# A change to a kernel

A Trainium2 kernel in Tile. Each change is traced through the code before it is run; then its result is given, and at the end why.

## The inputs

From the reference program:

~~~python
D_MODEL = 1024
BATCH = 1
SEQ = 1024
DEPTH = 1
HEAD_DIM = 64
MLA_HEADS = 8
MLA_Q_RANK = 256
MLA_KV_RANK = 128
MLA_NOPE_DIM = 64
MLA_ROPE_DIM = 32
MLA_V_DIM = HEAD_DIM
ROPE_THETA = 10000.0
DIL_HEADS = 8
DIL_PAIRS = ((128, 1), (512, 4), (2048, 16))
DIL_BLOCK = 128
DIL_WIDTH = DIL_HEADS * HEAD_DIM
MLA_WIDTH = MLA_HEADS * MLA_V_DIM
MIX_WIDTH = MLA_WIDTH + DIL_WIDTH
IN_SPLITS = (MLA_Q_RANK, MLA_KV_RANK, MLA_ROPE_DIM, DIL_WIDTH, DIL_WIDTH, DIL_WIDTH)
IN_WIDTH = sum(IN_SPLITS)
D_FF = 2816
CONV_WIDTH = 3
Q_BLOCK = 128
DN_ALPHA = (2.0 * DEPTH) ** 0.25
DN_BETA = (8.0 * DEPTH) ** -0.25
LN_EPS = 1e-5
RMS_EPS = 1e-6
kernel_name = "hybrid_mla_dilated_swa_convffn_deepnorm"
_drawn_inputs = setup_inputs
def setup_inputs(seed: int = 0) -> dict:
    key = jax.random.key(seed)
    ks = jax.random.split(key, 17)
    f32 = jnp.float32
    x = jax.random.normal(ks[0], (BATCH, SEQ, D_MODEL), f32)
    col_scale = jnp.concatenate([jnp.ones((IN_WIDTH - DIL_WIDTH,), f32),
                                 jnp.full((DIL_WIDTH,), DN_BETA, f32)])
    w_in = jax.random.normal(ks[1], (D_MODEL, IN_WIDTH), f32) * D_MODEL ** -0.5 * col_scale
    g_cq = 1.0 + 0.02 * jax.random.normal(ks[2], (MLA_Q_RANK,), f32)
    g_ckv = 1.0 + 0.02 * jax.random.normal(ks[3], (MLA_KV_RANK,), f32)
    w_uq = jax.random.normal(ks[4], (MLA_Q_RANK, MLA_HEADS, MLA_NOPE_DIM + MLA_ROPE_DIM), f32) * MLA_Q_RANK ** -0.5
    w_uk = jax.random.normal(ks[5], (MLA_KV_RANK, MLA_HEADS, MLA_NOPE_DIM), f32) * MLA_KV_RANK ** -0.5
    w_uv = jax.random.normal(ks[6], (MLA_KV_RANK, MLA_HEADS, MLA_V_DIM), f32) * MLA_KV_RANK ** -0.5 * DN_BETA
    w_o = jax.random.normal(ks[7], (MIX_WIDTH, D_MODEL), f32) * MIX_WIDTH ** -0.5 * DN_BETA
    ln1_g = 1.0 + 0.02 * jax.random.normal(ks[8], (D_MODEL,), f32)
    ln1_b = 0.02 * jax.random.normal(ks[9], (D_MODEL,), f32)
    w_up = jax.random.normal(ks[10], (D_MODEL, 2 * D_FF), f32) * D_MODEL ** -0.5 * DN_BETA
    conv_w = jax.random.normal(ks[11], (CONV_WIDTH, 2 * D_FF), f32) * CONV_WIDTH ** -0.5
    conv_b = 0.01 * jax.random.normal(ks[12], (2 * D_FF,), f32)
    w_down = jax.random.normal(ks[13], (D_FF, D_MODEL), f32) * D_FF ** -0.5 * DN_BETA
    ln2_g = 1.0 + 0.02 * jax.random.normal(ks[14], (D_MODEL,), f32)
    ln2_b = 0.02 * jax.random.normal(ks[15], (D_MODEL,), f32)
    return {"x": x, "w_in": w_in, "g_cq": g_cq, "g_ckv": g_ckv, "w_uq": w_uq,
            "w_uk": w_uk, "w_uv": w_uv, "w_o": w_o, "ln1_g": ln1_g, "ln1_b": ln1_b,
            "w_up": w_up, "conv_w": conv_w, "conv_b": conv_b, "w_down": w_down,
            "ln2_g": ln2_g, "ln2_b": ln2_b}
def setup_inputs(seed=0):
    import zlib
    import numpy as np
    out = dict(_drawn_inputs(seed))
    spreads = {}
    factors = {'g_cq': 8.0,
     'g_ckv': 8.0,
     'ln1_g': 8.418,
     'ln1_b': 8.096,
     'conv_b': 27.479,
     'ln2_g': 23.723,
     'ln2_b': 23.681}
    for name, (base, spread) in spreads.items():
        noise = np.random.default_rng([zlib.crc32(name.encode()), seed]).standard_normal(out[name].shape)
        drawn = base * np.exp(spread * noise) if base else spread * noise
        out[name] = __import__('jax').numpy.asarray(drawn.astype(out[name].dtype))
    for name, factor in factors.items():
        out[name] = (out[name] * factor).astype(out[name].dtype)
    return out
~~~

## The kernel

This version passes the check below. Lines that stand in the diff are not repeated here, as marked.

~~~python
import math
from contextlib import ExitStack
import numpy as np
import concourse.bass as bass
from concourse import mybir
F32 = mybir.dt.float32
I32 = mybir.dt.int32
F32R = mybir.dt.float32r
AF = mybir.ActivationFunctionType
ALU = mybir.AluOpType
S = 1024
DM = 1024
NT = S // 128
KT = DM // 128
FF = 2816
NF = FF // 128
HEADS = 8
ALPHA = 2.0 ** 0.25
LN_EPS = 1e-5
# ... lines 20 to 44 stand in the diff
            return ps.tile([128, 1024], F32, tag="S", bufs=2, name=name)
        def pT(name):
            return ps.tile([128, 512], F32, tag="T", bufs=2, name=name)
        def pO(name):
            return ps.tile([128, 512], F32, tag="O", bufs=1, name=name)
        def pM(name):
            return ps.tile([128, 512], F32, tag="M", bufs=1, name=name)
# ... lines 52 to 62 stand in the diff
            nc.tensor.matmul(acc, a[0], b[0], start=first, stop=False)
# ... lines 64 to 72 stand in the diff
            nc.vector.tensor_scalar(yi, yi, -1.0, float(0x5F3759DF), op0=ALU.mult, op1=ALU.add)
            for i in range(3):
                eng.tensor_tensor(t, y, y, op=ALU.mult)
                eng.tensor_tensor(t, t, x, op=ALU.mult)
                eng.tensor_scalar(t, t, -0.5, 1.5, op0=ALU.mult, op1=ALU.add)
# ... lines 78 to 83 stand in the diff
        nc.sync.dma_start(cws, cw)
        oT = [dram.tile([8, 128, 256], F32, name=f"oT{j}") for j in range(4)]
        x1d = [dram.tile([128, DM], F32, name=f"x1d{t}") for t in range(NT)]
        def attention(pair, par, passes, table, scale, vt):
            for j in range(4):
                P = []
                for qb in (2 * j, 2 * j + 1):
                    W = (qb + 1) * 128
                    sc = pS("sc")
                    n = 1 if W <= 512 else 2
                    w = W // n
                    for i, (Q, K) in enumerate(passes):
                        for c in range(n):
                            nc.tensor.matmul(sc[:, c * 512:c * 512 + w], Q[:, qb * 128:qb * 128 + 128],
                                             K[:, c * w:c * w + w], start=(i == 0), stop=(i == len(passes) - 1))
# ... lines 99 to 105 stand in the diff
                    nc.scalar.activation(p[:, :W].rearrange("p (a b) -> p a b", a=n), scv, AF.Exp,
# ... lines 107 to 113 stand in the diff
                for b in range(j + 1):
                    T = pT("T")
                    n = 0
                    plan = []
                    for kb in (2 * b, 2 * b + 1):
                        qs = [q for q in range(2) if 2 * j + q >= kb]
                        plan.append((kb, n, qs))
                        for q in qs:
                            nc.tensor.transpose(T[:, n:n + 128], P[q][:, kb * 128:kb * 128 + 128], ident)
                            n += 128
                    ph = half("ph", "ph")
                    pl = half("pl", "pl")
                    split(ph[:, :n], pl[:, :n], T[:, :n])
                    for kb, o, qs in plan:
                        w = 128 * len(qs)
                        dst = acc[:, 256 - w:256]
                        last = kb == 2 * j + 1
                        nc.tensor.matmul(dst, vt(kb), ph[:, o:o + w], start=(kb == 0), stop=False)
# ... lines 132 to 138 stand in the diff
                yield
        def run(gen):
            for _ in gen:
                pass
        def chain(*gens):
            for g in gens:
                yield from g
        def weave(main, fill, per):
            for _ in main:
                for _ in range(per):
                    if next(fill, 0) == 0:
                        break
            for _ in fill:
                pass
        dq = {}
        def evac_qk(pair, which, g, acc):
            c = slice(g * 512, g * 512 + 512)
            for par in range(2):
                key = (2 * pair + par, which)
                if key not in dq:
                    dq[key] = big(f"d{which}", (128, 1024), F32R)
                t = dq[key]
                a = slice(64 * par, 64 * par + 64)
                b = slice(64 - 64 * par, 128 - 64 * par)
                nc.scalar.activation(t[a, c], acc[a, :], AF.Copy)
                nc.vector.tensor_tensor(t[b, c], acc[a, :], t[a, c].bitcast(F32), op=ALU.subtract)
        def swap_q(head):
            t = dq[(head, 0)]
            u = big("dqs", (128, 1024), F32R)
            nc.gpsimd.dma_start(u[0:64, :], t[64:128, :])
            nc.gpsimd.dma_start(u[64:128, :], t[0:64, :])
            dq[(head, 2)] = u
        xh, xl = [], []
        def load_x(kt):
            r = raw("x_r")
            nc.sync.dma_start(r, xT[kt * 128:kt * 128 + 128, :])
            h, l = big("xh", dt=F32R), big("xl", dt=F32R)
            split(h, l, r)
            xh.append(h)
            xl.append(l)
        def x3(kt, s):
            return xh[kt][:, s], xl[kt][:, s]
        def load_slab(i):
            return load_split("wqk", wqk[i], (128, KT, 128))
        def w3(wt, kt):
            return wt[0][:, kt, :], wt[1][:, kt, :]
        def in_qk(pair):
            for which in range(2):
                wt = load_slab(2 * pair + which)
                for g in range(2):
                    acc = pM("acc_qk")
                    for kt in range(KT):
                        mm3(acc, w3(wt, kt), x3(kt, slice(g * 512, g * 512 + 512)), kt == 0, kt == KT - 1)
                        if kt % 2:
                            yield 1
                    evac_qk(pair, which, g, acc)
                if which == 0:
                    for par in range(2):
                        swap_q(2 * pair + par)
        w0 = load_slab(0)
        load_x(0)
        w1 = load_slab(1)
        accs = [pS("acc_q0"), pS("acc_k0")]
        for kt in range(KT):
            if kt + 1 < KT:
                load_x(kt + 1)
            for which, wt in enumerate((w0, w1)):
                for g in range(2):
                    s = slice(g * 512, g * 512 + 512)
                    mm3(accs[which][:, s], w3(wt, kt), x3(kt, s), kt == 0, kt == KT - 1)
        for which in range(2):
            for g in range(2):
                evac_qk(0, which, g, accs[which][:, g * 512:g * 512 + 512])
            if which == 0:
                for par in range(2):
                    swap_q(par)
        def evac_v(vts, t, acc):
            for pr in range(4):
                a = acc[:, pr * 128:pr * 128 + 128].rearrange("p (h e) -> p h e", h=2)
                o = vts[pr][t // 4][:, t % 4]
                nc.scalar.activation(o[:, :, 0:64], a, AF.Copy)
# ... lines 220 to 226 stand in the diff
            for kt in range(KT):
                wt = wvs[kt // 2]
                mm3(acc, x3(kt, slice(t * 128, t * 128 + 128)), w3(wt, kt % 2), kt == 0, kt == KT - 1)
# ... lines 230 to 290 stand in the diff
            weave(chain(dil_head(2 * pr), dil_head(2 * pr + 1)), fill, 1)
        mask = big("mask")
        nc.sync.dma_start(mask, mask_d)
        cs = []
        for i, d in enumerate((cse_d, cso_d)):
# ... lines 296 to 304 stand in the diff
            acc = pT("acc_vm")
            s = slice(t * 128, t * 128 + 128)
            mm3(acc, (ckv[0][:, s], ckv[1][:, s]), (uv[0], uv[1]), True, True)
            evac_v(vm, t, acc)
        def mla_k(pr):
            c = slice(pr * 128, pr * 128 + 128)
            for g in range(2):
                s = slice(g * 512, g * 512 + 512)
                acc = pM("acc_k")
                mm3(acc, (uk[0][:, c], uk[1][:, c]), (ckv[0][:, s], ckv[1][:, s]), True, True)
                split(KE[0][0:64, s], KE[1][0:64, s], acc[0:64, :])
                split(KO[0][64:128, s], KO[1][64:128, s], acc[64:128, :])
        def mla_q(h):
            c = slice(h * 128, h * 128 + 128)
            qh, ql = big("qh", dt=F32R), big("ql", dt=F32R)
            qf = tt("qf")
            for g in range(2):
                s = slice(g * 512, g * 512 + 512)
                acc = pM("acc_q")
                for b in range(2):
                    mm3(acc, (uq[b][0][:, c], uq[b][1][:, c]), (cT[b][0][:, s], cT[b][1][:, s]), b == 0, b == 1)
                nc.vector.tensor_tensor(qf[:, s], acc, cs[h % 2][:, s], op=ALU.mult)
                split(qh[:, s], ql[:, s], qf[:, s])
            return qh, ql
        qn = mla_q(0)
        wos = []
        for h in range(HEADS):
            qh, ql = qn
            K = KO if h % 2 else KE
            if h % 2 == 0:
                mla_k(h // 2)
            if h + 1 < HEADS:
# ... lines 337 to 348 stand in the diff
                t = big("lnv")
                nc.sync.dma_start(t, lnv[2 * i + k:2 * i + k + 1, :].to_broadcast([128, DM]))
                r.append(t)
            return r
        ln1 = load_ln(0)
        def layer_norm(hx, gb):
            st = small.tile([128, 2, 6], F32, tag="st", name="st")
            for c in range(2):
                nc.vector.bn_stats(st[:, c, :], hx[:, c * 512:c * 512 + 512])
            mv = small.tile([128, 2], F32, tag="mv", name="mv")
            nc.vector.bn_aggr(mv, st)
            rs = small.tile([128, 1], F32, tag="rs1", name="rs1")
            rsqrt(nc.vector, rs, mv[:, 1:2], 1, LN_EPS)
            nc.vector.tensor_scalar(hx, hx, mv[:, 0:1], rs, op0=ALU.subtract, op1=ALU.mult)
            nc.vector.tensor_tensor(hx, hx, gb[0], op=ALU.mult)
            nc.vector.tensor_tensor(hx, hx, gb[1], op=ALU.add)
        x1T = [[(big("x1h", (128, 2, 512), F32R), big("x1l", (128, 2, 512), F32R)) for _ in range(4)]
               for _ in range(2)]
# ... lines 367 to 373 stand in the diff
            acc = pS("acc_o")
            for pr in range(8):
                for c in range(2):
                    s = slice(c * 512, c * 512 + 512)
                    mm3(acc[:, s], (oh[:, pr, :], ol[:, pr, :]), (wos[pr][0][:, s], wos[pr][1][:, s]),
                        pr == 0, pr == 7)
            hx = pt("hx")
            for c in range(2):
                s = slice(c * 512, c * 512 + 512)
                nc.vector.scalar_tensor_tensor(hx[:, s], xr[:, s], ALPHA, acc[:, s], op0=ALU.mult, op1=ALU.add)
            layer_norm(hx, ln1)
            nc.sync.dma_start(x1d[t], hx)
            g, tq = t // 4, t % 4
            for c in range(2):
                T = pT("Tx")
                for i in range(4):
                    nc.tensor.transpose(T[:, i * 128:i * 128 + 128],
                                        hx[:, (4 * c + i) * 128:(4 * c + i) * 128 + 128], ident)
                for kp in range(2):
                    h, l = x1T[g][2 * c + kp]
                    src = T[:, kp * 256:kp * 256 + 256].rearrange("p (a b) -> p a b", a=2)
                    split(h[:, :, tq * 128:tq * 128 + 128], l[:, :, tq * 128:tq * 128 + 128], src)
        act = []
        def up(i):
            wt = load_split("wup", wup[i], (128, KT, 128))
            acc = pS("acc_u")
            for g in range(2):
                for kt in range(KT):
                    h, l = x1T[g][kt // 2]
                    mm3(acc[:, g * 512:g * 512 + 512], w3(wt, kt), (h[:, kt % 2, :], l[:, kt % 2, :]),
                        kt == 0, kt == KT - 1)
            y = pt("y")
            nc.scalar.activation(y, acc, AF.Identity, scale=cws[:, i, 2:3], bias=cws[:, i, 3:4])
            nc.vector.scalar_tensor_tensor(y[:, 1:], acc[:, :S - 1], cws[:, i, 1:2], y[:, 1:],
                                           op0=ALU.mult, op1=ALU.add)
            nc.vector.scalar_tensor_tensor(y[:, 2:], acc[:, :S - 2], cws[:, i, 0:1], y[:, 2:],
                                           op0=ALU.mult, op1=ALU.add)
            return y
        for f in range(NF):
# ... lines 413 to 451 stand in the diff
    d = (np.arange(128)[:, None] + 896 - np.arange(1024)[None, :]).astype(np.float64)
    c = (((d >= 0) & (d <= 128)).astype(np.float64) + ((d >= 0) & (d <= 512) & (d % 4 == 0))
         + ((d >= 0) & (d % 16 == 0)))
    lnc = np.log(np.where(c > 0, c, 1.0))
    dtab = np.stack([np.where(c > 0, 8.0 * (lnc - 2.0 ** -(h + 1) * d), NEG) for h in range(8)]).astype(f)
    mask = np.where(d >= 0, 0.0, NEG).astype(f)
    freqs = (10000.0 ** (-(np.arange(16) / 16.0))).astype(f)
# ... lines 459 to 469 stand in the diff
    x, w_in, w_uq = A(x)[0], A(w_in), A(w_uq)
    def slab(w):
        return w.reshape(KT, 128, w.shape[1]).transpose(1, 0, 2)
    qk = []
    for pr in range(4):
# ... lines 475 to 482 stand in the diff
        w = w_uq[:, h]
        rope = np.concatenate([w[:, 64:96], w[:, 80:96], w[:, 64:80]], axis=1)
        uq.append(np.concatenate([w[:, :64], rope] if h % 2 == 0 else [rope, w[:, :64]], axis=1))
    wuq = np.concatenate(uq, axis=1).reshape(2, 128, 1024)
    lnv = np.stack([A(ln1_g), A(ln1_b), A(ln2_g), A(ln2_b)])
    w_up = A(w_up)
    wup, cwl = [], []
    cwb = np.concatenate([A(conv_w), A(conv_b)[None]], axis=0)
    for f in range(NF):
        for b in (0, FF):
            c = slice(b + 128 * f, b + 128 * f + 128)
# ... lines 494 to 505 stand in the diff
    from concourse.bass_utils import run_bass_kernel_spmd as _run
    nc = _bacc.Bacc("TRN2", target_bir_lowering=False, num_devices=1)
    arrays, args = {}, []
    for name, a in zip(_NAMES, _lay_out(**inputs)):
        a = np.ascontiguousarray(a)
        arrays[f"in_{name}"] = a
        args.append(nc.dram_tensor(f"in_{name}", a.shape, mybir.dt.from_np(a.dtype), kind="ExternalInput").ap())
    args.append(nc.dram_tensor("out_0", (1, S, DM), F32, kind="ExternalOutput").ap())
    with _tile.TileContext(nc) as tc:
        layer_kernel(tc, *args[:-1], args[-1].rearrange("b s d -> (b s) d"))
    r = _run(nc, [arrays], core_ids=[0])
    return r.results[0]["out_0"]
~~~

## The check

Each version is built for the chip and then run in the instruction-level simulator with its race detector on. The run must end, and the outputs must be finite and agree with the reference within bounds. A version can fail by a data race, a semaphore race, a deadlock, NaN or inf, wrong values, a read of memory that it has not written, or a refusal by the build. The simulator fills memory that was never written with NaN and refuses most reads of bytes that still belong to an earlier tile. Tile gives a tile its slot at its first write; tiles of one tag take their slots in the order in which the code first writes them, while other ready work may be reordered; a deadlock over slots is found when the kernel is built.

## Change 1, to the kernel above

~~~diff
--- before.py
+++ after.py
@@ -20,25 +20,27 @@
 RMS_EPS = 1e-6
 NEG = -1.0e30
 def layer_kernel(tc, xT, xn, wqk, wv, wc, gc, wuq, wuk, wuv, wo, lnv, wup, cw, wdn,
-                 ident_d, dtab_d, mask_d, cse_d, cso_d, csn_d, out):
+                 ident_d, dtab_d, mask_d, cse_d, cso_d, krt_d, out):
     nc = tc.nc
     ctx = ExitStack()
     with ctx:
         ec = ctx.enter_context
         const = ec(tc.tile_pool(name="const", bufs=1))
-        k4 = ec(tc.tile_pool(name="k4", bufs=40))
+        k4 = ec(tc.tile_pool(name="k4", bufs=36))
         rot = ec(tc.tile_pool(name="rot", bufs=2))
-        small = ec(tc.tile_pool(name="small", bufs=8))
+        small = ec(tc.tile_pool(name="small", bufs=5))
         ps = ec(tc.tile_pool(name="ps", bufs=1, space=bass.MemoryType.PSUM))
         dram = ec(tc.tile_pool(name="dram", bufs=1, space=bass.MemoryType.DRAM))
         def big(name, shape=(128, 1024), dt=F32):
             return k4.tile(list(shape), dt, tag="k4", name=name)
         def raw(name, shape=(128, 1024)):
-            return rot.tile(list(shape), F32, tag="raw", bufs=2, name=name)
+            return rot.tile(list(shape), F32, tag="raw", bufs=3, name=name)
         def pt(name, shape=(128, 1024), dt=F32):
             return rot.tile(list(shape), dt, tag="P", bufs=3, name=name)
         def tt(name, shape=(128, 1024), dt=F32):
             return rot.tile(list(shape), dt, tag="T", bufs=2, name=name)
+        def wt_tile(name, shape, dt=F32R):
+            return rot.tile(list(shape), dt, tag="w", bufs=4, name=name)
         def half(name, tag, shape=(128, 512), dt=F32R):
             return rot.tile(list(shape), dt, tag=tag, bufs=2, name=name)
         def pS(name):
@@ -52,11 +54,11 @@
         def split(hi, lo, src):
             nc.scalar.activation(hi, src, AF.Copy)
             nc.vector.tensor_tensor(lo, src, hi.bitcast(F32), op=ALU.subtract)
-        def load_split(name, src, shape):
+        def load_split(name, src, shape, alloc=wt_tile):
             r = raw(name + "_r", shape)
             nc.sync.dma_start(r, src)
-            hi = big(name + "_h", shape, F32R)
-            lo = big(name + "_l", shape, F32R)
+            hi = alloc(name + "_h", shape, dt=F32R)
+            lo = alloc(name + "_l", shape, dt=F32R)
             split(hi, lo, r)
             return hi, lo
         def mm3(acc, a, b, first, last):
@@ -64,9 +66,9 @@
             nc.tensor.matmul(acc, a[0], b[1], start=False, stop=False)
             nc.tensor.matmul(acc, a[1], b[0], start=False, stop=last)
         def rsqrt(eng, out, v, n, eps):
-            x = small.tile([128, n], F32, tag="rx", bufs=4, name="rx")
-            y = small.tile([128, n], F32, tag="ry", bufs=4, name="ry")
-            t = small.tile([128, n], F32, tag="rt", bufs=4, name="rt")
+            x = small.tile([128, n], F32, tag="rx", bufs=2, name="rx")
+            y = small.tile([128, n], F32, tag="ry", bufs=2, name="ry")
+            t = small.tile([128, n], F32, tag="rt", bufs=2, name="rt")
             nc.vector.tensor_scalar(x, v, eps, None, op0=ALU.add)
             yi = y.bitcast(I32)
             nc.vector.tensor_scalar(yi, x.bitcast(I32), 1, None, op0=ALU.logical_shift_right)
@@ -78,6 +80,8 @@
                 eng.tensor_tensor(out if i == 2 else y, y, t, op=ALU.mult)
         ident = const.tile([128, 128], F32, name="ident")
         nc.sync.dma_start(ident, ident_d)
+        ones = const.tile([128, 128], F32, name="ones")
+        nc.gpsimd.memset(ones, 1.0)
         gcs = const.tile([128, 3], F32, name="gcs")
         nc.sync.dma_start(gcs, gc)
         cws = const.tile([128, 2 * NF, 4], F32, name="cws")
@@ -99,7 +103,7 @@
                     scv = sc.rearrange("p (a b) -> p a b", a=2)[:, :n, :w]
                     tv = table[:, 1024 - W:1024].rearrange("p (a b) -> p a b", a=n)
                     m = small.tile([128, 1], F32, tag="m", name="m")
-                    nc.vector.tensor_tensor_reduce(out=scv, in0=scv, in1=tv, scale=-scale, scalar=3.0e38,
+                    nc.vector.tensor_tensor_reduce(out=scv, in0=scv, in1=tv, scale=scale(qb), scalar=3.0e38,
                                                    op0=ALU.add, op1=ALU.min, accum_out=m)
                     p = pt("p")
                     den = small.tile([128, 1], F32, tag="den", name="den")
@@ -107,7 +111,7 @@
                                          bias=m, scale=-1.0, accum_out=den)
                     rden = small.tile([128, 1], F32, tag="rden", name="rden")
                     nc.vector.reciprocal(rden, den)
-                    nc.gpsimd.tensor_scalar(p[:, :W], p[:, :W], rden, None, op0=ALU.mult)
+                    nc.gpsimd.tensor_scalar(p[:, :W], p[:, :W], rden, 1.0, op0=ALU.mult, op1=ALU.mult)
                     P.append(p)
                     yield
                 acc = pO("acc")
@@ -132,7 +136,7 @@
                         nc.tensor.matmul(dst, vt(kb), pl[:, o:o + w], start=False, stop=last)
                 bot = small.tile([64, 256], F32, tag="bot", bufs=2, name="bot")
                 nc.scalar.activation(bot, acc[64:128, :256], AF.Copy)
-                o = small.tile([128, 256], F32, tag="o", bufs=3, name="o")
+                o = small.tile([128, 256], F32, tag="o", bufs=2, name="o")
                 r = slice(64 * par, 64 * par + 64)
                 nc.vector.tensor_tensor(o[r], acc[0:64, :256], bot, op=ALU.add)
                 nc.sync.dma_start(oT[j][pair, r, :], o[r])
@@ -220,7 +224,7 @@
                 nc.vector.tensor_tensor(o[:, :, 64:128], a, o[:, :, 0:64].bitcast(F32), op=ALU.subtract)
         def v_tiles(name):
             return [[big(name, (128, 4, 2, 128), F32R) for _ in range(2)] for _ in range(4)]
-        wvs = [load_split("wv", wv[i], (128, 2, 512)) for i in range(4)]
+        wvs = [load_split("wv", wv[i], (128, 2, 512), big) for i in range(4)]
         vd = v_tiles("vd")
         for t in range(NT):
             acc = pT("acc_v")
@@ -230,61 +234,79 @@
             evac_v(vd, t, acc)
         cT = {}
         KE, KO = {}, {}
+        rs = const.tile([128, 16], F32, name="rs")
+        rq = const.tile([128, 8], F32, name="rq")
         def in_c():
-            wcs = [load_split("wc", wc[i], (128, 2, 448)) for i in range(4)]
-            csn = half("csn", "ph", (128, NT, 64), F32)
-            nc.sync.dma_start(csn, csn_d)
-            for b in range(3):
+            ms = const.tile([128, 3, 8], F32, name="ms")
+            for b in range(2):
                 cT[b] = (big("cTh", dt=F32R), big("cTl", dt=F32R))
-            for i in range(2):
-                KE[i] = big("KE", dt=F32R)
-                KO[i] = big("KO", dt=F32R)
-            for tg in range(4):
-                cns = []
-                for t in (2 * tg, 2 * tg + 1):
+            ckf = big("ckf")
+            for i in range(4):
+                wt = load_split("wc", wc[i], (128, KT, 128))
+                if i == 3:
+                    krt = big("krt")
+                    nc.sync.dma_start(krt, krt_d)
+                    for k in range(2):
+                        KE[k] = big("KE", dt=F32R)
+                        KO[k] = big("KO", dt=F32R)
+                for g in range(2):
+                    s = slice(g * 512, g * 512 + 512)
                     acc = pM("acc_c")
                     for kt in range(KT):
-                        wt = wcs[kt // 2]
-                        mm3(acc[:, :448], x3(kt, slice(t * 128, t * 128 + 128)), w3(wt, kt % 2),
-                            kt == 0, kt == KT - 1)
+                        mm3(acc, w3(wt, kt), x3(kt, s), kt == 0, kt == KT - 1)
                         if kt % 2:
                             yield 1
-                    sq = small.tile([128, 256], F32, tag="o", bufs=3, name="sq")
-                    ms = small.tile([128, 2], F32, tag="ms", name="ms")
-                    nc.scalar.activation(sq, acc[:, 0:256], AF.Square, scale=1.0 / 16.0, accum_out=ms[:, 0:1])
-                    nc.scalar.activation(sq[:, :128], acc[:, 256:384], AF.Square, scale=1.0 / math.sqrt(128.0),
-                                         accum_out=ms[:, 1:2])
-                    rs = small.tile([128, 2], F32, tag="rs", name="rs")
-                    rsqrt(nc.gpsimd, rs, ms, 2, RMS_EPS)
-                    cn = big("cn", (128, 512))
-                    nc.vector.tensor_scalar(cn[:, 0:256], acc[:, 0:256], rs[:, 0:1], None, op0=ALU.mult)
-                    nc.vector.tensor_scalar(cn[:, 256:384], acc[:, 256:384], rs[:, 1:2], None, op0=ALU.mult)
-                    kr = small.tile([128, 64], F32, tag="kr", bufs=2, name="kr")
-                    nc.vector.tensor_tensor(kr, acc[:, 384:448], csn[:, t, :], op=ALU.mult)
-                    for i in range(4):
-                        nc.vector.tensor_tensor(cn[:, 384 + 32 * i:416 + 32 * i], kr[:, 0:32], kr[:, 32:64],
-                                                op=ALU.add)
-                    cns.append(cn)
-                s = slice(tg * 256, tg * 256 + 256)
-                for b in range(4):
-                    T = pT("Tc")
-                    for i in range(2):
-                        nc.tensor.transpose(T[:, i * 128:i * 128 + 128], cns[i][:, b * 128:b * 128 + 128], ident)
-                    T = T[:, :256]
-                    if b < 3:
-                        h, l = cT[b]
-                        nc.scalar.activation(h[:, s], T, AF.Copy, scale=gcs[:, b:b + 1])
-                        nc.vector.scalar_tensor_tensor(l[:, s], T, gcs[:, b:b + 1], h[:, s].bitcast(F32),
+                    if i == 3:
+                        t0 = half("t0", "ph", (64, 512), F32)
+                        t1 = half("t1", "pl", (64, 512), F32)
+                        nc.vector.tensor_tensor(t0, acc[0:64, :], krt[0:64, s], op=ALU.mult)
+                        nc.vector.tensor_tensor(t1, acc[64:128, :], krt[64:128, s], op=ALU.mult)
+                        nc.vector.tensor_tensor(t0, t0, t1, op=ALU.add)
+                        split(KO[0][0:64, s], KO[1][0:64, s], t0)
+                        nc.scalar.activation(KE[0][64:128, s], t0, AF.Copy)
+                        nc.vector.tensor_tensor(KE[1][64:128, s], t0, KO[0][0:64, s].bitcast(F32),
+                                                op=ALU.subtract)
+                        continue
+                    sq = half("sq", "ph", (128, 512), F32)
+                    nc.scalar.activation(sq, acc, AF.Square)
+                    gs = gcs[:, i:i + 1]
+                    if i < 2:
+                        h, l = cT[i]
+                        nc.scalar.activation(h[:, s], acc, AF.Copy, scale=gs)
+                        nc.vector.scalar_tensor_tensor(l[:, s], acc, gs, h[:, s].bitcast(F32),
                                                        op0=ALU.mult, op1=ALU.subtract)
                     else:
-                        split(KE[0][64:128, s], KE[1][64:128, s], T[64:128, :])
-                        split(KO[0][0:64, s], KO[1][0:64, s], T[0:64, :])
+                        nc.scalar.activation(ckf[:, s], acc, AF.Copy, scale=gs)
+                    T = pT("Tms")
+                    for q in range(4):
+                        nc.tensor.matmul(T[:, q:q + 1], sq[:, q * 128:q * 128 + 128], ones[:, 0:1],
+                                         start=True, stop=True)
+                    nc.vector.tensor_copy(ms[:, i, 4 * g:4 * g + 4], T[:, 0:4])
+                if i == 2:
+                    mv = small.tile([128, 16], F32, tag="mvc", bufs=1, name="mvc")
+                    nc.vector.tensor_tensor(mv[:, 0:8], ms[:, 0, :], ms[:, 1, :], op=ALU.add)
+                    nc.vector.tensor_scalar(mv[:, 0:8], mv[:, 0:8], 1.0 / 256.0, None, op0=ALU.mult)
+                    nc.vector.tensor_scalar(mv[:, 8:16], ms[:, 2, :], 1.0 / 128.0, None, op0=ALU.mult)
+                    rsqrt(nc.vector, rs, mv, 16, RMS_EPS)
+                    nc.vector.tensor_scalar(rq, rs[:, 0:8], -1.0 / math.sqrt(96.0), None, op0=ALU.mult)
+                    yield 1
+            cT[2] = (big("ckh", dt=F32R), big("ckl", dt=F32R))
+            for g in range(2):
+                s = slice(g * 512, g * 512 + 512)
+                dg = half("dg", "ph", (128, 4, 128), F32)
+                T = pT("Tbc")
+                for q in range(4):
+                    nc.gpsimd.tensor_scalar(dg[:, q, :], ident, rs[:, 8 + 4 * g + q:9 + 4 * g + q], 1.0,
+                                            op0=ALU.mult, op1=ALU.mult)
+                    nc.tensor.matmul(T[:, q * 128:q * 128 + 128], ones, dg[:, q, :], start=True, stop=True)
+                nc.vector.tensor_tensor(ckf[:, s], ckf[:, s], T, op=ALU.mult)
+                split(cT[2][0][:, s], cT[2][1][:, s], ckf[:, s])
                 yield 1
         def dil_head(h):
             tab = tt("tab")
             nc.sync.dma_start(tab, dtab_d[h])
             q1, k1, q2 = dq[(h, 0)], dq[(h, 1)], dq[(h, 2)]
-            yield from attention(4 + h // 2, h % 2, [(q1, k1), (q2, k1)], tab, 0.125,
+            yield from attention(4 + h // 2, h % 2, [(q1, k1), (q2, k1)], tab, lambda qb: -0.125,
                                  lambda kb: vd[h // 2][kb // 4][:, kb % 4, h % 2, :])
         for pr in range(4):
             fill = in_qk(pr + 1) if pr < 3 else in_c()
@@ -296,9 +318,9 @@
             c = big("cs")
             nc.sync.dma_start(c, d)
             cs.append(c)
-        uq = [load_split("uq", wuq[i], (128, 1024)) for i in range(2)]
-        uv = load_split("uv", wuv, (128, 512))
-        uk = load_split("uk", wuk, (128, 512))
+        uq = [load_split("uq", wuq[i], (128, 1024), big) for i in range(2)]
+        uv = load_split("uv", wuv, (128, 512), big)
+        uk = load_split("uk", wuk, (128, 512), big)
         ckv = cT[2]
         vm = v_tiles("vm")
         for t in range(NT):
@@ -337,12 +359,12 @@
                 qn = mla_q(h + 1)
             if h >= 6:
                 for i in range(3):
-                    wos.append(load_split("wo", wo[len(wos)], (128, 1024)))
+                    wos.append(load_split("wo", wo[len(wos)], (128, 1024), big))
             run(attention(h // 2, h % 2, [(qh, K[0]), (qh, K[1]), (ql, K[0])], mask,
-                          1.0 / math.sqrt(96.0),
+                          lambda qb: rq[:, qb:qb + 1],
                           lambda kb: vm[h // 2][kb // 4][:, kb % 4, h % 2, :]))
         while len(wos) < 8:
-            wos.append(load_split("wo", wo[len(wos)], (128, 1024)))
+            wos.append(load_split("wo", wo[len(wos)], (128, 1024), big))
         def load_ln(i):
             r = []
             for k in range(2):
@@ -367,7 +389,7 @@
         for t in range(NT):
             ot = raw("ot", (128, 8, 128))
             nc.sync.dma_start(ot, oT[t // 2][:, :, (t % 2) * 128:(t % 2) * 128 + 128].rearrange("r p t -> p r t"))
-            oh, ol = big("oh", (128, 8, 128), F32R), big("ol", (128, 8, 128), F32R)
+            oh, ol = wt_tile("oh", (128, 8, 128)), wt_tile("ol", (128, 8, 128))
             split(oh, ol, ot)
             xr = tt("xr")
             nc.sync.dma_start(xr, xn[t * 128:t * 128 + 128, :])
@@ -413,39 +435,56 @@
             ya = up(2 * f)
             yg = up(2 * f + 1)
             nc.scalar.activation(yg, yg, AF.Gelu_apprx_tanh)
-            a = big("act")
+            a = big("act") if f < 20 else tt("act")
             nc.vector.tensor_tensor(a, ya, yg, op=ALU.mult)
             act.append(a)
         ln2 = load_ln(1)
         TAIL = 4
+        def residual(t, acc):
+            xr = pt("x1r")
+            nc.sync.dma_start(xr, x1d[t])
+            hx = big("h2")
+            for c in range(2):
+                s = slice(c * 512, c * 512 + 512)
+                nc.vector.scalar_tensor_tensor(hx[:, s], xr[:, s], ALPHA, acc[c], op0=ALU.mult, op1=ALU.add)
+            return hx
+        def finish(t, hx):
+            layer_norm(hx, ln2)
+            nc.sync.dma_start(out[t * 128:t * 128 + 128, :], hx)
+        pending = []
         for g in range(2):
             s0, s1, t0, t1, o0, m0 = pS("a0"), pS("a1"), pT("a2"), pT("a3"), pO("a4"), pM("a5")
             accs = [(s0[:, :512], s0[:, 512:]), (s1[:, :512], s1[:, 512:]), (t0, t1), (o0, m0)]
-            def prep(f):
-                wt = load_split("wdn", wdn[f], (128, 1024))
-                ah, al = half("ah", "ph"), half("al", "pl")
-                split(ah, al, act[f][:, g * 512:g * 512 + 512])
-                return wt, ah, al
             def down(f, tq, wt, ah, al):
                 s = slice(tq * 128, tq * 128 + 128)
                 for c in range(2):
                     d = slice(c * 512, c * 512 + 512)
                     mm3(accs[tq][c], (ah[:, s], al[:, s]), (wt[0][:, d], wt[1][:, d]), f == 0, f == NF - 1)
+            held = []
             for f in range(NF):
-                wt, ah, al = prep(f)
-                for tq in range(4):
+                tail = g == 1 and f >= NF - TAIL
+                wt = load_split("wdn", wdn[f], (128, 1024), big if tail else wt_tile)
+                if tail:
+                    hl = big("ahl", (128, 2, 512), F32R)
+                    ah, al = hl[:, 0, :], hl[:, 1, :]
+                else:
+                    ah, al = half("ah", "ph"), half("al", "pl")
+                split(ah, al, act[f][:, g * 512:g * 512 + 512])
+                if tail:
+                    held.append((f, wt, ah, al))
+                else:
+                    for tq in range(4):
+                        down(f, tq, wt, ah, al)
+                if g == 1 and f % 4 == 2 and pending:
+                    finish(*pending.pop(0))
+            for tq in range(4):
+                for f, wt, ah, al in held:
                     down(f, tq, wt, ah, al)
-            for tq in range(4):
-                t = 4 * g + tq
-                xr = tt("x1r")
-                nc.sync.dma_start(xr, x1d[t])
-                hx = pt("h2")
-                for c in range(2):
-                    s = slice(c * 512, c * 512 + 512)
-                    nc.vector.scalar_tensor_tensor(hx[:, s], xr[:, s], ALPHA, accs[tq][c],
-                                                   op0=ALU.mult, op1=ALU.add)
-                layer_norm(hx, ln2)
-                nc.sync.dma_start(out[t * 128:t * 128 + 128, :], hx)
+                hx = residual(4 * g + tq, accs[tq])
+                if g == 0:
+                    pending.append((tq, hx))
+                else:
+                    finish(4 + tq, hx)
 def _constants():
     f = np.float32
     ident = np.eye(128, dtype=f)
@@ -459,11 +498,11 @@
     ang = (np.arange(S, dtype=f)[:, None] * freqs[None, :]).astype(np.float64)
     cos, sin = np.cos(ang).astype(f), np.sin(ang).astype(f)
     n = np.concatenate([cos, cos, -sin, sin], axis=1)
-    csn = np.ascontiguousarray(n.reshape(NT, 128, 64).transpose(1, 0, 2))
+    krt = np.concatenate([cos.T] * 4 + [-sin.T, sin.T] * 2, axis=0)
     one = np.ones((64, S), f)
     cse = np.concatenate([one, n.T], axis=0)
     cso = np.concatenate([n.T, one], axis=0)
-    return ident, dtab, mask, np.ascontiguousarray(cse), np.ascontiguousarray(cso), csn
+    return ident, dtab, mask, np.ascontiguousarray(cse), np.ascontiguousarray(cso), krt
 def _lay_out(x, w_in, g_cq, g_ckv, w_uq, w_uk, w_uv, w_o, ln1_g, ln1_b, w_up, conv_w, conv_b, w_down,
              ln2_g, ln2_b):
     A = lambda a: np.ascontiguousarray(np.asarray(a))
@@ -475,8 +514,9 @@
         for b in (416, 928):
             qk.append(slab(w_in[:, b + 128 * pr:b + 128 * pr + 128]))
     wv = w_in[:, 1440:1952].reshape(4, 2, 128, 512).transpose(0, 2, 1, 3)
-    wcc = np.concatenate([w_in[:, :416], w_in[:, 400:416], w_in[:, 384:400]], axis=1)
-    wc = wcc.reshape(4, 2, 128, 448).transpose(0, 2, 1, 3)
+    kr, ks = w_in[:, 384:416], np.concatenate([w_in[:, 400:416], w_in[:, 384:400]], axis=1)
+    wc = np.stack([slab(w) for w in (w_in[:, :128], w_in[:, 128:256], w_in[:, 256:384],
+                                     np.concatenate([kr, kr, ks, ks], axis=1))])
     gc = np.concatenate([A(g_cq), A(g_ckv)]).reshape(3, 128).T
     uq = []
     for h in range(8):
@@ -494,12 +534,12 @@
             wup.append(slab(w_up[:, c]))
             cwl.append(cwb[:, c].T)
     cw = np.stack(cwl, axis=1)
-    ident, dtab, mask, cse, cso, csn = _constants()
+    ident, dtab, mask, cse, cso, krt = _constants()
     return [x.T, x, np.stack(qk), wv, wc, gc, wuq, A(w_uk).reshape(128, 512), A(w_uv).reshape(128, 512),
             A(w_o).reshape(8, 128, 1024), lnv, np.stack(wup), cw, A(w_down).reshape(NF, 128, 1024),
-            ident, dtab, mask, cse, cso, csn]
+            ident, dtab, mask, cse, cso, krt]
 _NAMES = ["xT", "xn", "wqk", "wv", "wc", "gc", "wuq", "wuk", "wuv", "wo", "lnv", "wup", "cw", "wdn",
-          "ident", "dtab", "mask", "cse", "cso", "csn"]
+          "ident", "dtab", "mask", "cse", "cso", "krt"]
 def kernel(**inputs):
     import concourse.bacc as _bacc
     import concourse.tile as _tile
~~~

### Trace

1. The diff, hunk by hunk.
 - Header: `csn_d` becomes `krt_d`; `k4` goes from 40 to 36 slots, `small` from 8 to 5, `raw` from 2 to 3; new tag `w` with 4 slots, reached through `wt_tile`.
 - `load_split` takes `alloc`, by default `wt_tile`; the `rsqrt` tags go from 4 to 2.
 - New constant `ones`, written by a gpsimd memset.
 - `attention`: scale is now `scale(qb)`; the gpsimd normalisation gets a second op; `o` goes from 3 to 2.
 - `wvs` is loaded with `big`.
 - `in_c` is rewritten: `rs`, `rq`, `ms`, `ckf`, `krt`, matmuls against `ones`, `dg`.
 - `uq`, `uv`, `uk`, `wo` use `big`; `oh`, `ol` use tag `w`.
 - The last two `act` tiles use tag `T`; the down loop gets `held` and `pending`.
 - The host layout builds `krt` and a four-slab `wc`.

2. Does SBUF still fit? By partition: `k4` 36 × 4096 = 147456. `rot`: raw 12288, P 12288, T 8192, w 16384, ph 4096, pl 4096, together 57344. `const`: ident 512, ones 512, gcs 32 (padded), cws 704, rs 64, rq 32, ms 96, together 1952. `small`: st 5 × 64, seven-number tags mv, rs1, m, den, rden at 5 × 32 each (800), rx, ry, rt 2 × 64 each (384), bot 2048, o 2048, mvc 64, together 5664. ("Seven-number" is wrong: those are five tags, and 5 × 160 = 800 is the figure used.) The total is 212416 bytes. The Trainium skill's SBUF page gives about 208 KiB usable. It fits by about 400.

3. Do the new operands suit their engines? `rq` holds the negative scale that `scale=-scale` used to make, and the dilated lambda gives -0.125, so the sign is kept. The gpsimd compute ops touch `p`, `rden`, `ones`, `ident`, `rs`, `dg`, all SBUF. In `in_c` the PSUM tensor operands come one per vector op: `acc` with `krt`, `T` with `ckf`. Nothing illegal is met there.

4. Is `rs` right in layout? `T[:, q:q + 1]` receives `sq` slice transposed times `ones[:, 0:1]`, so token q·128+p lands on partition p, column 4g+q. `rq[:, qb:qb + 1]` then scales query rows of block qb. The diagonal `dg` multiplied by `ones` broadcasts the key scale over partitions. The four column matmuls each start and stop alone, so clearing bits in the shared bank costs nothing.

5. Next, the slots of tag `k4`, cut by four. Which tiles left it? The query/key slabs `w0`, `w1` moved to `w`, as did the later slabs. What remains before the V projection:
 - `load_x`: `xh` and `xl`, 8 each, 16 tiles. All are read again by `in_qk(1..3)` and `in_c`, so none is freed here.
 - `evac_qk(0, ...)`: `d0` for two heads and `d1` for two heads, 4 tiles.
 - `swap_q(0)`, `swap_q(1)`: 2 tiles `dqs`. All six are read by `dil_head(0)` and `dil_head(1)`.
 - `wvs = [load_split("wv", wv[i], (128, 2, 512), big) for i in range(4)]`: 8 tiles.
 The sum is 30.

6. The V loop run by hand. `o = vts[pr][t // 4][:, t % 4]`, with `v_tiles` making 4 × 2 tiles of [128, 4, 2, 128], 4096 bytes each.
 - t = 0: first write of `vd[0..3][0]`, 4 slots, 34 in use.
 - t = 1 to 3: the same four tiles, no new slot.
 - t = 4: first write of `vd[0][1]` takes slot 35, `vd[1][1]` slot 36, and `vd[2][1]` needs a 37th, `vd[3][1]` a 38th.
 The old pool of 40 held these 38. The new one has 36.

7. Could a slot come free in time? Question one: the `wvs` tiles. Every t reads all four pairs through `wt = wvs[kt // 2]`, so the first is released only after the t = 7 products. Those need `acc = pT("acc_v")`, tag `T` in PSUM with `bufs=2`. The t = 4 accumulator is held until its evacuation into `vd[2][1]` and `vd[3][1]` ends. The t = 5 accumulator takes the other buffer and must be evacuated into the same two missing tiles. The t = 6 accumulator has no buffer, so t = 7 is never reached.

8. Question two: the six `dq` tiles. Head 0's are freed after its last score block, qb = 7. Each score block writes a `P` tile, of which there are 3, and these are freed only by transposes into `T = pT("T")`. That tile comes after `acc_v` t = 6 and t = 7 in the order of its tag, so no transposes run and the fourth `p` finds no slot. Head 0 stops after three score blocks.

9. Question three: could the six `dq` tiles be taken later, leaving room? They and `dqs` stand before `wvs` in the code, and tiles of one tag are first written in code order, so they hold slots before the first `wvs` tile. Question four: the `x` tiles have readers in `in_qk(1)` onward, whose output `d0` is itself a later `k4` tile. No release is possible, and the wait is a cycle: `vd[2][1]` waits for a `k4` slot, the slot for t = 7, t = 7 for a PSUM `T` buffer, the buffer for `vd[2][1]`.

10. The remaining places, briefly. In the weave the current pair's 6, the next pair's 6, 16 for x and 8 for `vd` make 36, which would just fit. `held` takes 4 × 3 `k4` tiles beside 20 `act` and some `h2`, with the two `ln2` tiles; this is tight too, but lies far behind the first cycle.

11. Weighing: the values and the SBUF total hold up; the `k4` demand of 38 against 36 in the V projection does not depend on schedule, since tag order fixes it. The forecast is a slot deadlock, found while the kernel is built.

Verdict before the run: it deadlocks (chance of passing: 4 in 100).

### Result

The version deadlocked.

~~~text
DeadlockException: Deadlock detected!
Tile tab_1208 (needed by I-1209, InstDMACopy from kernel.py::307) is waiting for a slot of tag 'T' of pool 'rot' (bufs=2); all of that tag's slots are held by tab_574, tab_925.
Tile wqk_h_1223 (needed by I-1225, InstActivation from kernel.py::55) is waiting for a slot of tag 'w' of pool 'rot' (bufs=4); all of that tag's slots are held by wqk_h_589, wqk_h_813, wqk_l_590, wqk_l_814.
Tile wqk_r_2079 (needed by I-2080, InstDMACopy from kernel.py::59) is waiting for a slot of tag 'raw' of pool 'rot' (bufs=3); all of that tag's slots are held by wqk_r_1221, wqk_r_1445, wqk_r_1855.
Tile vd_305 (needed by I-469, InstActivation from kernel.py::223) is waiting for a slot of tag 'k4' of pool 'k4' (bufs=36); all of that tag's slots are held by d0_250, d0_253, d1_266, d1_269, dqs_260, dqs_263, vd_300, vd_301, vd_302, vd_303, vd_304, vd_306, wv_h_278, wv_h_284, wv_h_290, wv_h_296, wv_l_279, wv_l_285, wv_l_291, wv_l_297, xh_100, xh_114, xh_132, xh_150, xh_168, xh_186, xh_204, xh_222, xl_101, xl_115, xl_133, xl_151, xl_169, xl_187, xl_205, xl_223.
Tile acc_v_506 (needed by I-507, InstMatmult from kernel.py::65) is waiting for a slot of tag 'T' of pool 'ps' (bufs=2); all of that tag's slots are held by acc_v_440, acc_v_473.
Tile acc_qk_675 (needed by I-676, InstMatmult from kernel.py::65) is waiting for a slot of tag 'M' of pool 'ps' (bufs=1); all of that tag's slots are held by acc_qk_593.
Tile sc_738 (needed by I-739, InstMatmult from kernel.py::101) is waiting for a slot of tag 'S' of pool 'ps' (bufs=2); all of that tag's slots are held by sc_658, sc_719.
Tile p_663 (needed by I-665, InstActivation from kernel.py::110) is waiting for a slot of tag 'P' of pool 'rot' (bufs=3); all of that tag's slots are held by p_581, p_605, p_646.
If the tiles on a line above must be live at the same time, raise bufs= for their tag or give some of them another tag.
  line 554, in kernel: with _tile.TileContext(nc) as tc:
~~~

## Trying a fix

Steps 5 to 7 found this: `vd_305` waits for one of 36 `k4` slots, `acc_v_506` for the PSUM `T` slots of `acc_v_440` and `acc_v_473`. A repair can remove two `k4` tiles here; tag `w`, idle after `w0` and `w1`, can carry `wvs` tiles.

~~~diff
--- before.py
+++ after.py
@@ -225,5 +225,5 @@
         def v_tiles(name):
             return [[big(name, (128, 4, 2, 128), F32R) for _ in range(2)] for _ in range(4)]
-        wvs = [load_split("wv", wv[i], (128, 2, 512), big) for i in range(4)]
+        wvs = [load_split("wv", wv[i], (128, 2, 512), big if i > 1 else wt_tile) for i in range(4)]
         vd = v_tiles("vd")
         for t in range(NT):
~~~

Four `wvs` tiles move to `w`, leaving 16 + 6 + 4 + 8 = 34 in `k4`. Both tags have 4096-byte slots, so SBUF does not grow. `w` fills until t = 7; the next slab waits, but the V projection needs nothing later. The first weave reaches exactly 36, as do 16 `x1T` with 20 `act`. The main risk is a fault in the rewritten `in_c` or tail that this deadlock hid. Chance of passing: 83 in 100.

The patched version passed the check.

The run agrees with the count of 34 against 36, and the rewritten `in_c` and the tail showed no further fault in the check; the patched version was not run on a chip. The patch cures the fault for the check. It gives up the overlap in which the next pair's slab could enter `w` during the V projection, and half of the `big` placement of `wvs`. By the same count, moving one pair would leave exactly 36, untested.

## Why change 1 failed

Tiles of one tag take their slots at first write, in code order, and a slot comes free only after the last access to its tile. A phase whose live tiles outnumber the slots therefore stops when those accesses wait, directly or through another tag, for the tiles that are missing. That slots are taken at first write, in code order, comes from the slot behaviour stated under the check. Before the change, the pool's 40 slots covered the demand of 38 in the V projection; the change left 36.

On a chip. The build stops while the instructions are being ordered, so no program exists and nothing reaches a chip.

The trace in hindsight. Steps 5 to 7 decided it, and the patched version, with four of the tiles moved to `w`, built and passed.

Step 4 leaves the group out of "token q·128+p": that counts within the 512 tokens of group g, and the token is 512·g + q·128 + p. The column 4g+q is right.

Step 8 is loose in "Head 0 stops after three score blocks": three blocks got their `p` tile, but `sc_658` and `sc_719` also hold slots, so a fourth and a fifth score tile were begun. The conclusion that the six tiles stay live is unaffected.

Step 10 is false in setting the `held` tail beside 20 `act` tiles and calling it tight. That tail begins at g = 1, f = 18, when `act[0]` to `act[17]` have had their last read in the code before it, and the pending `h2` tiles are finished at f = 2, 6, 10 and 14. Of the 20, only `act[18]` and `act[19]` are still needed there. The 36 in the weave is right, and the patched version, which needs the same 36, built.

To carry over. When a tag loses slots or gains tiles, list by name the tiles still live in it at each phase, including those kept on it by an explicit allocator argument, and, where they outnumber the slots, check whether a slot can come free before the missing tile is written, following the waits through every other tag, PSUM included.
